# A change to a kernel

A Trainium2 kernel in Tile. Each change is traced through the code before it is run; then its result is given, and at the end why.

## The inputs

From the reference program:

~~~python
D_MODEL = 1024
BATCH = 1
SEQ = 1024
DEPTH = 1
DEC_BATCH = 8
DEC_SEQ = 1
PAST_LEN = 4096
PAGE_SIZE = 128
EXPAND = 2
D_MIX = EXPAND * D_MODEL
C_A = 3 * D_MIX // 8
HD_A = 64
H_A = C_A // HD_A
PATTERNS = ((128, 1), (512, 4), (2048, 16))
MAX_WINDOW = 2048
DIL_BLOCK = 128
C_B = D_MIX // 4
G_B = 8
SGU_CHUNK = 128
C_C = D_MIX - C_A - C_B
K_C = 128
H_C = C_C // K_C
V_C = C_C // H_C
HG_CHUNK = 16
SPLITS = (C_A,) * 4 + (C_B,) * 3 + (C_C,) * 4
N_IN = sum(SPLITS)
EPS = 1e-6
F32 = jnp.float32
kernel_name = 'hybrid_dilated_sgu_hgrn2_step'
_first_inputs = setup_inputs
_narrow_inputs = setup_inputs
_drawn_inputs = setup_inputs
def setup_inputs(seed: int = 0) -> dict:
    key = jax.random.key(seed)
    ks = jax.random.split(key, 18)
    nrm = jax.random.normal
    wbuf = min(MAX_WINDOW, PAST_LEN)
    return {
        'x_prompt': nrm(ks[0], (BATCH, SEQ, D_MODEL), F32),
        'x_sample': nrm(ks[1], (DEC_BATCH, DEC_SEQ, D_MODEL), F32),
        'cache_k': nrm(ks[2], (DEPTH, DEC_BATCH, wbuf, H_A, HD_A), F32),
        'cache_v': nrm(ks[3], (DEPTH, DEC_BATCH, wbuf, H_A, HD_A), F32),
        'state_hgrn': 0.5 * nrm(ks[4], (DEPTH, DEC_BATCH, H_C, K_C, V_C), F32),
        'norm_g': 1.0 + 0.02 * nrm(ks[5], (DEPTH, D_MODEL), F32),
        'w_in': nrm(ks[6], (DEPTH, D_MODEL, N_IN), F32) * D_MODEL ** -0.5,
        'q_norm_g': 1.0 + 0.02 * nrm(ks[7], (DEPTH, C_A), F32),
        'k_norm_g': 1.0 + 0.02 * nrm(ks[8], (DEPTH, C_A), F32),
        'sgu_ln_g': 1.0 + 0.02 * nrm(ks[9], (DEPTH, C_B), F32),
        'sgu_ln_b': 0.02 * nrm(ks[10], (DEPTH, C_B), F32),
        'sgu_w': nrm(ks[11], (DEPTH, G_B, SGU_CHUNK, SGU_CHUNK), F32) * SGU_CHUNK ** -0.5,
        'sgu_b': 0.02 * nrm(ks[12], (DEPTH, G_B, SGU_CHUNK), F32),
        'hgrn_lb_logits': 0.5 * nrm(ks[13], (DEPTH, C_C), F32),
        'hgrn_norm_g': 1.0 + 0.02 * nrm(ks[14], (DEPTH, C_C), F32),
        'w_out': nrm(ks[15], (DEPTH, D_MIX, D_MODEL), F32) * D_MIX ** -0.5,
    }
def setup_inputs(seed=0):
    import zlib
    import numpy as np
    out = dict(_first_inputs(seed))
    spreads = {}
    factors = {}
    for name, (base, spread) in spreads.items():
        noise = np.random.default_rng([zlib.crc32(name.encode()), seed]).standard_normal(out[name].shape)
        drawn = base * np.exp(spread * noise) if base else spread * noise
        out[name] = jnp.asarray(drawn.astype(out[name].dtype))
    for name, factor in factors.items():
        out[name] = (out[name] * factor).astype(out[name].dtype)
    return out
def setup_inputs(seed=0):
    out = dict(_narrow_inputs(seed))
    wider = {'q_norm_g': 12.0,
     'k_norm_g': 3.28,
     'sgu_ln_g': 3.24,
     'sgu_ln_b': 3.06,
     'sgu_b': 11.83,
     'hgrn_norm_g': 8.73}
    for name, times in wider.items():
        mean = out[name].mean()
        out[name] = (mean + times * (out[name] - mean)).astype(out[name].dtype)
    return out
def setup_inputs(seed=0):
    import zlib
    import numpy as np
    out = dict(_drawn_inputs(seed))
    spreads = {}
    factors = {'q_norm_g': 5.29}
    for name, (base, spread) in spreads.items():
        noise = np.random.default_rng([zlib.crc32(name.encode()), seed]).standard_normal(out[name].shape)
        drawn = base * np.exp(spread * noise) if base else spread * noise
        out[name] = jnp.asarray(drawn.astype(out[name].dtype))
    for name, factor in factors.items():
        out[name] = (out[name] * factor).astype(out[name].dtype)
    return out
~~~

## The kernel

This version passes the check below. Parts that the changes do not touch are left out, as marked.

~~~python
from contextlib import ExitStack
import numpy as np
import concourse.bass as bass
import concourse.tile as tile
from concourse import mybir
F32 = mybir.dt.float32
F32R = mybir.dt.float32r
BF16 = mybir.dt.bfloat16
U8 = mybir.dt.uint8
AF = mybir.ActivationFunctionType
ALU = mybir.AluOpType
AX = mybir.AxisListType
PSUM = bass.MemoryType.PSUM
DRAM = bass.MemoryType.DRAM
P = 128
D = 1024
KD = D // P
S = 1024
NT = S // P
NS = 8
L = S + NS
TC = L // 3
NW = 256
HA = 12
E = 64
CB = 512
HC = 6
EPS = 1e-6
WB = 2048
OFF_Q, OFF_K, OFF_V, OFF_AZ = 0, 768, 1536, 2304
OFF_BU, OFF_BV, OFF_BZ = 3072, 3584, 4096
OFF_CQ, OFF_CF, OFF_CI, OFF_CZ = 4608, 5376, 6144, 6912
LEVELS = (32, 8, 2)
RUNS = ((0, 1, 3), (3, 3, 1), (4, 2, 2))
NEG = -3.0e38
BIG = 3.0e38
LIM = 43.0
N_BIG, N_S2, N_S2B, N_PQ, N_W, N_WL, N_GT, N_RAW, N_E = 16, 6, 2, 5, 4, 4, 2, 6, 3
def _count(d):
    d = np.asarray(d)
    c = ((d >= 0) & (d <= 128)).astype(np.float32)
    c += ((d >= 0) & (d <= 512) & (d % 4 == 0))
    c += ((d >= 0) & (d <= 2048) & (d % 16 == 0))
    return c.astype(np.float32)
def shape_constants():
    i = np.arange(P)
    o = np.arange(NT)
    c = {}
    c["ident"] = np.eye(P, dtype=np.float32)
    tok = 4 * (i % 32) + i // 32
    cm = np.zeros((P, NT, P), np.float32)
# ... lines 52 to 59 left out
    for li, w in enumerate(LEVELS[1:]):
        for blk, (k, q) in enumerate(((0, 1), (1, 2), (2, 3), (1, 3), (0, 2), (0, 3))):
            t = (4 * w * np.arange(8 // w)[:, None] + q * w + np.arange(w)[None, :]).reshape(-1)
            o = 96 + 96 * li + 16 * blk
            lm[:, o:o + 16] = np.tile((i[:, None] % 32 // (4 * w) == t // (4 * w)) & (i[:, None] // w % 4 == k), 2)
# ... lines 65 to 75 left out
def hybrid_step(tc, ins, outs, parts=("A", "D", "B", "C", "O"), dbg=None):
# ... lines 77 to 81 left out
    def mm(out, lhsT, rhs, start, stop):
        nc.tensor.matmul(out, lhsT=lhsT, rhs=rhs, start=start, stop=stop)
    with tc.tile_pool(name="const", bufs=1) as cp, tc.tile_pool(name="sb", bufs=1) as sb, \
            tc.tile_pool(name="ps", bufs=1, space=PSUM) as pm:
        def wk(nm, shape=(P, L), dt=F32):
            return sb.tile(list(shape), dt, tag="big", name=nm, bufs=N_BIG)
        def inp(nm, shape=(P, L), dt=F32):
            return sb.tile(list(shape), dt, tag="big", name=nm, bufs=N_BIG)
        def s2(nm, dt=F32, shape=(P, 512)):
            return sb.tile(list(shape), dt, tag="s2", name=nm, bufs=N_S2)
        def ee(nm, shape=(P, 512), dt=F32):
            return sb.tile(list(shape), dt, tag="e", name=nm, bufs=N_E)
        def s2b(nm, dt=F32, shape=(P, 512)):
            return sb.tile(list(shape), dt, tag="s2b", name=nm, bufs=N_S2B)
        def pq(nm, shape=(P, 512), dt=F32):
            return sb.tile(list(shape), dt, tag="pq", name=nm, bufs=N_PQ)
        def small(nm, n, p=P, dt=F32, bufs=2, tag=None):
            return sb.tile([p, n], dt, tag=tag or f"sm{n}", name=nm, bufs=bufs)
        def psum(tag, nm, bufs, n=512):
            return pm.tile([P, n], F32, tag=tag, name=nm, bufs=bufs)
        def p_proj(nm):
            return psum("proj", nm, 2)
        def p_tr(nm):
            return psum("tr", nm, 1)
        def p_st(nm):
            return psum("st", nm, 4)
        def p_pv(nm):
            return psum("pv", nm, 1)
        def p_dk(nm):
            return psum("tr", nm, 1)
        def p_big(nm):
            return psum("st", nm, 4)
        tc.keep_in_program_order(nc.scalar.preload_act_table_set("natural_log_exp_and_others"))
        def gate(dst, ps, nm):
            t = small(nm, TC, tag="gt", bufs=N_GT)
            nc.vector.tensor_scalar(dst, ps, -LIM, None, ALU.max)
            nc.scalar.activation(t, dst, AF.Exp, scale=-1.0)
            nc.scalar.activation(t, t, AF.Ln, bias=1.0)
            nc.scalar.activation(t, t, AF.Exp, scale=-1.0)
            nc.vector.tensor_tensor(dst, dst, t, ALU.mult)
        def rstd(out, ss, scale, tmp, t2):
            nc.vector.tensor_scalar(tmp, ss, scale, EPS, ALU.mult, ALU.add)
            nc.scalar.activation(out, tmp, AF.Ln)
            nc.scalar.activation(out, out, AF.Exp, scale=-0.5)
            nc.vector.tensor_tensor(t2, out, out, ALU.mult)
            nc.vector.scalar_tensor_tensor(tmp, tmp, -0.5, t2, ALU.mult, ALU.mult)
            nc.vector.scalar_tensor_tensor(out, tmp, 1.5, out, ALU.add, ALU.mult)
        ident = cp.tile([P, P], F32, name="ident")
        nc.scalar.dma_start(ident, ins["ident"])
        ones = cp.tile([P, P], F32, name="ones")
        nc.gpsimd.memset(ones, 1.0)
        eps = cp.tile([P, 1], F32, name="eps")
        nc.vector.memset(eps, EPS)
        tiny = cp.tile([P, 1], F32, name="tiny")
        nc.vector.memset(tiny, 1.0e-37)
        ysT = cp.tile([P, 2 * KD, NS], F32, name="ysT")
# ... lines 138 to 140 left out
        def load_w(cols, nm):
            blk = []
            for i in range(KD // 2):
                hi = sb.tile([P, 2, NW], F32R, tag="whi", name=f"wh_{nm}_{i}", bufs=N_W)
                lo = sb.tile([P, 2, NW], F32R, tag="wlo", name=f"wl_{nm}_{i}", bufs=N_WL)
                raw = sb.tile([P, 2, NW], F32, tag="raw", name=f"wr_{nm}_{i}", bufs=N_RAW)
# ... lines 147 to 154 left out
        hs = cp.tile([P, KD, NS], F32, name="hs")
        h_t = [[sb.tile([P, 4, L], F32R, tag="h", name=f"h{w}{j}", bufs=4) for j in range(2)] for w in range(2)]
        def h_sl(w, k, sl):
            return h_t[w][k // 4][:, k % 4, sl]
# ... lines 159 to 191 left out
        def wsl(blk, k, a, b):
            hi, lo, _ = blk[k // 2]
            return hi[:, k % 2, a:b], lo[:, k % 2, a:b]
        def proj_nat(blk, t, out):
            for k in range(KD):
                whi, wlo = wsl(blk, k, 0, NW)
                sl = slice(t * P, (t + 1) * P)
                mm(out, h_sl(0, k, sl), whi, k == 0, False)
                mm(out, h_sl(0, k, sl), wlo, False, False)
                mm(out, h_sl(1, k, sl), whi, False, k == KD - 1)
        def rows8(ps, K, i0=0, n=None):
            n = n or len(K)
            for i, (rows, w) in enumerate(K, i0):
                g = 32 * (i % 4)
                mm(ps[g:g + NS, :NW], rows, w, i < 4, i >= n - 4)
        def add_groups(dst, ps):
            nc.scalar.copy(dst, ps[32:32 + NS, :NW])
            for g in (64, 96, 0):
                nc.vector.tensor_tensor(dst, ps[g:g + NS, :NW], dst, ALU.add)
        def proj_nat_s(blk, nm):
            ps = p_proj(f"pss_{nm}")
            rows8(ps, [(hs[:, k, :], blk[k // 2][2][:, k % 2, :]) for k in range(KD)])
            dst = small(f"sd_{nm}", NW, NS, tag="sdst")
            add_groups(dst, ps)
            return dst
        def proj_T(blk, a, c, out):
            for k in range(KD):
                whi, wlo = wsl(blk, k, a, a + P)
                sl = slice(c * TC, (c + 1) * TC)
                mm(out, whi, h_sl(0, k, sl), k == 0, False)
                mm(out, whi, h_sl(1, k, sl), False, False)
                mm(out, wlo, h_sl(0, k, sl), False, k == KD - 1)
        new_k, new_v = (outs[n][0, 0].rearrange("s h e -> s (h e)") for n in ("o_kp", "o_vp"))
        masks = sb.tile([P, 2, NT, P], BF16, tag="mask", name="masks", bufs=1)
# ... lines 226 to 229 left out
        qkg = cp.tile([P, 2, 6], F32, name="qkg")
# ... lines 231 to 272 left out
        def s_out(n):
            return outs[n][0, :, 0].rearrange("b h e -> b (h e)")
        VW = 2 * (E + 1)
        def v_proj(sp):
            blk = load_w([(OFF_V + sp * NW, NW)], f"v{sp}")
            st = proj_nat_s(blk, f"v{sp}")
            V = []
# ... lines 280 to 306 left out
        def v_far(p):
            vr = pq(f"vf{p}", (P, 4, P))
            nc.sync.dma_start(vr, v_d[:, p * P:(p + 1) * P].rearrange("(k r) c -> k r c", r=4))
            fh = ee(f"fh{p}", (P, 4, VW), F32R)
            fl = (pq if p % 2 else ee)(f"fl{p}", (P, 4, P), F32R)
            nc.gpsimd.memset(fh.rearrange("p t (h e) -> p t h e", h=2)[:, :, :, E].bitcast(F32), 1.0)
            hi = fh.rearrange("p a (h e) -> p a h e", h=2)[:, :, :, 0:E]
            src = vr.rearrange("p a (h e) -> p a h e", h=2)
            nc.scalar.copy(hi, src)
            nc.gpsimd.tensor_tensor(fl.rearrange("p a (h e) -> p a h e", h=2), src, hi.bitcast(F32), ALU.subtract)
            return fh, fl
        def az_proj(sp):
            blk = load_w([(OFF_AZ + sp * NW, NW)], f"az{sp}")
            Z = [inp(f"az{sp}_{j}") for j in range(2)]
            for j in range(2):
                for c in range(3):
                    ps = p_proj(f"paz{sp}_{j}_{c}")
                    proj_T(blk, j * P, c, ps[:, :TC])
                    gate(Z[j][:, c * TC:(c + 1) * TC], ps[:, :TC], f"azt{sp}_{j}_{c}")
                nc.scalar.copy(ysT[:, 2 * sp + j, :], Z[j][:, S:L])
            return Z
        def qk_layout(p, nats):
            T = {(n, h): wk(f"{n}{p}_{h}", (P if n in ("KK", "QQ") else E + 1, S), F32R)
# ... lines 330 to 356 left out
        GROUPS = ([[(0, 0, 4)], [(3, 3, 1), (1, 1, 3)], [(2, 2, 2)]],
                  [[(4, 4, 4)], None, [(7, 7, 1), (5, 5, 3)], [(6, 6, 2), (3, 4, 1)]])
        def attn_head(p, h, tiles, V, F, z):
# ... lines 360 to 362 left out
            for qc in range(2):
                M = small(f"M{p}_{h}_{qc}", 12, tag="M")
# ... lines 365 to 376 left out
                M = M[:, 8:12] if qc else M[:, 0:8:2]
# ... lines 378 to 382 left out
            for qc in range(2):
# ... lines 384 to 386 left out
                for gi, parts in enumerate(groups):
# ... lines 388 to 390 left out
                    if parts is None:
# ... lines 392 to 395 left out
                        o = 512
                    else:
                        for kb, q0, nb in parts:
                            qs = slice(q0 * P, (q0 + nb) * P)
                            c0 = (q0 - 4 * qc) * P
                            prods.append((slice(o, o + nb * P), slice(kb * P, (kb + 1) * P), [QQ[:, qs], Q1[:, qs]],
                                          vh[:, kb], vl[:, kb], lambda m, c0=c0, n=nb * P: pv[0:m, c0:c0 + n]))
                            o += nb * P
                    for cols, ks, (qa, qb), _, _, _ in prods:
                        mm(st[:, cols], KK[:, ks], qa, True, False)
                        mm(st[:, cols], K1[:, ks], qb, False, True)
                    plo = s2(f"pl{nm}", F32R)
                    nc.scalar.activation(st[:, :o], st[:, :o], AF.Exp)
                    if parts is None:
                        s3 = st.rearrange("p (r j) -> p r j", r=4)
                        nc.vector.scalar_tensor_tensor(s3, s3, BIG, cmask[:, None, 5 * P:6 * P].to_broadcast([P, 4, P]),
                                                       ALU.min, ALU.mult)
                    elif parts[-1][0] == 3:
                        for c, m in ((0, P), (2 * P, 2 * P)):
                            n = 2 * P - c // 2
                            nc.vector.scalar_tensor_tensor(st[:, c:c + n], st[:, c:c + n], BIG, cmask[:, m:m + n],
                                                           ALU.min, ALU.mult)
                    else:
                        m0 = P if len(parts) == 1 else 0
                        nc.vector.scalar_tensor_tensor(st[:, :o], st[:, :o], BIG, cmask[:, m0:m0 + o], ALU.min, ALU.mult)
                    phi = s2(f"ph{nm}", F32R)
                    nc.scalar.copy(phi[:, :o], st[:, :o])
                    nc.vector.tensor_tensor(plo[:, :o], st[:, :o], phi[:, :o].bitcast(F32), ALU.subtract)
                    for i, (cols, _, _, v, l, out) in enumerate(prods):
                        v1 = v[:, h * (E + 1):(h + 1) * (E + 1)]
                        mm(out(E + 1), v1, phi[:, cols], gi == 0 and i == 0, False)
                        mm(out(E), l[:, h * E:(h + 1) * E], phi[:, cols], False, False)
                        mm(out(E + 1), v1, plo[:, cols], False, gi == len(groups) - 1 and i == len(prods) - 1)
                r = slice(h * E, (h + 1) * E)
                cs = slice(qc * 512, qc * 512 + 512)
                nc.scalar.copy(den[qc][E + 32 * h:E + 32 * h + 1, :], pv[E:E + 1, :])
                zv = z[r, cs].rearrange("p (b i r) -> p b r i", b=4, r=4)
                nc.vector.tensor_tensor(zv, zv, pv4[0:E], ALU.mult)
        def attn_core(p, nats, V, z, tiles=None):
            tiles = tiles or qk_layout(p, nats)
            F = v_far(p)
            for h in range(2):
                attn_head(p, h, tiles[h], V, F, z)
            return p, z
        def normalise(p, z):
            for qc in range(2):
                cs = slice(qc * 512, qc * 512 + 512)
                pb = p_big(f"pb{p}_{qc}")
                mm(pb, sel, den[qc], True, True)
                nc.scalar.activation(pb, pb, AF.Ln)
                nc.scalar.activation(pb, pb, AF.Exp, scale=-1.0)
                zv = z[:, cs].rearrange("p (b i r) -> p b r i", b=4, r=4)
                nc.vector.tensor_tensor(zv, zv, pb.rearrange("p (b r i) -> p b r i", b=4, r=4), ALU.mult)
            nc.sync.dma_start(y_d[p * P:(p + 1) * P, :], z[:, :S])
# ... lines 450 to 454 left out
        def attention():
            done = None
            for sp in range(3):
# ... lines 458 to 461 left out
                V = v_proj(sp)
                Z = az_proj(sp)
# ... lines 464 to 469 left out
        osT = cp.tile([P, HC, NS], F32, name="osT")
        zsT = cp.tile([P, HC, NS], F32, name="zsT")
        gn = cp.tile([P, HC], F32, name="gn")
        tc.keep_in_program_order(nc.scalar.dma_start(gn, ins["hgrn_norm_g"][0].rearrange("(h v) -> v h", v=P)))
        lb = cp.tile([P, HC], F32, name="lb")
        lb1 = cp.tile([P, HC], F32, name="lb1")
# ... lines 476 to 485 left out
        def c_proj_qf(h):
            blk = load_w([(OFF_CQ + h * P, P), (OFF_CF + h * P, P)], f"cqf{h}")
            f, q, kk = inp(f"f{h}"), inp(f"q{h}"), inp(f"k{h}")
            for j, dst in ((1, kk), (0, q)):
                for c in range(3):
                    ps = p_proj(f"pc{h}_{j}_{c}")
                    proj_T(blk, j * P, c, ps[:, :TC])
                    cs = slice(c * TC, (c + 1) * TC)
                    if j == 0:
                        gate(q[:, cs], ps[:, :TC], f"qt{h}_{c}")
                    else:
                        nc.scalar.activation(kk[:, cs], ps[:, :TC], AF.Exp, scale=-1.0)
                if j == 1:
                    nc.vector.tensor_scalar(kk, kk, 2.0 ** 62, None, ALU.min)
                    nc.scalar.activation(f, kk, AF.Ln, bias=1.0)
                    nc.scalar.activation(f, f, AF.Exp, scale=-1.0)
                    for c in range(3):
                        cs = slice(c * TC, (c + 1) * TC)
                        t = small(f"ft{h}_{c}", TC, tag="gt", bufs=N_GT)
                        nc.vector.scalar_tensor_tensor(t, kk[:, cs], 1.0, f[:, cs], ALU.add, ALU.mult)
                        nc.vector.scalar_tensor_tensor(f[:, cs], t, 2.0, f[:, cs], ALU.subtract, ALU.mult)
            nc.vector.scalar_tensor_tensor(kk, kk, lb1[:, h:h + 1], f, ALU.mult, ALU.mult)
            nc.scalar.activation(f, f, AF.Identity, scale=lb1[:, h:h + 1], bias=lb[:, h:h + 1])
            qw = small(f"qs{h}", 5 * NS, tag="qs", bufs=2)
            nc.gpsimd.memset(qw[:, 3 * NS:], 0.0)
            qs = qw[:, 0:3 * NS].rearrange("p (a b) -> p a b", a=3)
            for i, x in enumerate((q, f, kk)):
                nc.scalar.copy(qs[:, i, :], x[:, S:L])
            return q, f, kk, qw
        def c_proj_i(hp):
            blk = load_w([(OFF_CI + hp * NW, NW)], f"ci{hp}")
            st = proj_nat_s(blk, f"ci{hp}")
            nc.sync.dma_start(qkv_d[3, :, hp * NW:(hp + 1) * NW], st)
            V = [inp(f"V{hp}_{j}", (P, NT, P)) for j in range(2)]
            for g in range(4):
                ps = p_proj(f"pi{hp}_{g}").rearrange("p (a b) -> p a b", a=2)
                for j in range(2):
                    proj_nat(blk, 2 * g + j, ps[:, j, :])
                for j in range(2):
                    nc.scalar.copy(V[j][:, 2 * g:2 * g + 2, :], ps[:, :, j * P:(j + 1) * P])
            return V
        def c_proj_z(hp):
            blk = load_w([(OFF_CZ + hp * NW, NW)], f"cz{hp}")
            Z = [inp(f"cz{hp}_{j}") for j in range(2)]
            for j in range(2):
                for c in range(3):
                    ps = p_proj(f"pcz{hp}_{j}_{c}")
                    proj_T(blk, j * P, c, ps[:, :TC])
                    gate(Z[j][:, c * TC:(c + 1) * TC], ps[:, :TC], f"czt{hp}_{j}_{c}")
            for j in range(2):
                nc.scalar.copy(zsT[:, 2 * hp + j, :], Z[j][:, S:L])
            return Z
        def levels(nm, b, q, f, G, H):
            T = []
            for li, w in enumerate(LEVELS):
                n = 64 // w
                t = s2(f"T{nm}_{li}", shape=(P, 640))
                K = t[:, 0:256]
                Q = t[:, 256:640].rearrange("p (b n w) -> p b n w", b=6, w=w)
                g3, h3 = (x[:, b].rearrange("p (n w) -> p n w", w=w) for x in (G, H))
                g4, q4 = (x[:, b].rearrange("p (n j w) -> p j n w", j=4, w=w) for x in (G, q))
                nc.vector.tensor_tensor(K.rearrange("p (n w) -> p n w", w=w), g3[:, :, w - 1:w].to_broadcast([P, 4 * n, w]),
                                        h3, ALU.subtract)
                nc.vector.tensor_tensor(Q[:, 0:3], g4[:, 1:4], g4[:, 0:3, :, w - 1:w].to_broadcast([P, 3, n, w]), ALU.subtract)
                nc.scalar.activation(t[:, 0:448], t[:, 0:448], AF.Exp)
                dec = small(f"dec{nm}_{li}", 2 * n, tag="dec").rearrange("p (j n) -> p j n", j=2)
                nc.scalar.copy(dec, Q[:, 0:2, :, w - 1])
                nc.vector.tensor_tensor(Q[:, 0:3], Q[:, 0:3], q4[:, 1:4], ALU.mult)
                nc.vector.tensor_tensor(Q[:, 3], Q[:, 2], dec[:, 1, :, None].to_broadcast([P, n, w]), ALU.mult)
                nc.vector.tensor_tensor(Q[:, 4:6], Q[:, 1:4:2], dec[:, 0:1, :, None].to_broadcast([P, 2, n, w]), ALU.mult)
                T.append((K.rearrange("p (c s) -> p c s", c=2), t[:, 256:640].rearrange("p (b c s) -> p c b s", b=6, c=2)))
            last = ee(f"T{nm}_q", (P, 8, 48))
            nc.scalar.copy(last[:, :, 0:32], q[:, b].rearrange("p (g s) -> p g s", s=32))
            nc.vector.tensor_tensor(last[:, :, 32:], *(x[:, b].rearrange("p (g n t) -> p g n t", g=8, t=2)[:, :, :, 1]
                                                       for x in (f, q)), ALU.mult)
            return T, last
        def c_head(h, q, f, kk, qw, V, z, At, lmask, dmask):
            G, eG, H = (wk(f"{n}{h}") for n in ("G", "eG", "H"))
            nc.scalar.activation(H[:, :S], kk[:, :S], AF.Ln, bias=tiny)
            nc.vector.tensor_scalar(G[:, :S], f[:, :S], 2.0 ** -63, None, ALU.max)
            nc.scalar.activation(G[:, :S], G[:, :S], AF.Ln)
            for c in range(NT):
                cs = slice(c * P, (c + 1) * P)
                nc.vector.tensor_tensor_scan(G[:, cs], ones, G[:, cs], 0.0, ALU.mult, ALU.add)
                if c % 4 == 3:
                    cs = slice((c - 3) * P, (c + 1) * P)
                    nc.vector.tensor_tensor(H[:, cs], G[:, cs], H[:, cs], ALU.subtract)
            nc.scalar.activation(eG[:, :S], G[:, :S], AF.Exp)
            eL = small(f"eL{h}", NT)
            nc.vector.tensor_copy(eL, eG[:, :S].rearrange("p (c s) -> p c s", s=P)[:, :, P - 1])
            G3 = G[:, :S].rearrange("p (c s) -> p c s", s=P)
            nc.vector.tensor_tensor(eG[:, :S], eG[:, :S], q[:, :S], ALU.mult)
            S0 = None
            for half in range(2):
                b = slice(half * 512, half * 512 + 512)
                pk = p_st(f"pk{h}_{half}")
                ki = ee(f"ki{h}_{half}")
                for c in range(4):
                    ks, g = slice(c * P, (c + 1) * P), 4 * half + c
                    nc.scalar.activation(ki[:, ks], H[:, g * P:(g + 1) * P], AF.Exp, scale=-1.0, bias=G3[:, g, P - 1:P])
                    nc.tensor.transpose(pk[:, ks], ki[:, ks], ident)
                kT = s2b(f"kT{h}_{half}")
                nc.scalar.copy(kT, pk)
                po = p_pv(f"po{h}_{half}")
                for c0 in (0, 2):
                    g0 = half * 4 + c0
                    T, last = levels(f"{h}_{g0}", slice(g0 * P, (g0 + 2) * P), q, f, G, H)
                    la = p_big(f"lv{h}_{g0}")
                    l0, l1, l2 = la[:, 0:192].rearrange("p (c x) -> p c x", c=2), la[:, 192:288], la[:, 288:384]
                    lt = la[:, 384:480].rearrange("p (c x) -> p c x", c=2)
                    ls2 = p_st(f"ls{h}_{g0}")[:, 0:256].rearrange("p (c v) -> p c v", c=2)
                    for c2 in range(2):
                        for r in range(3):
                            ks = slice(32 * r, 32 * r + 32)
                            K, Q = T[0]
                            for o, b0, n in ((0, 0, 1), (32, 4, 2)) if r == 0 else ((0, 0, 2), (64, 3, 1)) if r == 1 else ((0, 0, 3),):
                                mm(l0[ks, c2, o:o + 32 * n], K[:, c2, ks], Q[:, c2, b0:b0 + n, :], True, True)
                        for lv, (K, Q) in ((l1, T[1]), (l2, T[2])):
                            lv = lv.rearrange("p (b c x) -> p b c x", b=6, c=2)
                            for r in range(4):
                                ks = slice(32 * r, 32 * r + 32)
                                mm(lv[ks, :, c2, :], K[:, c2, ks], Q[:, c2, :, 8 * r:8 * r + 8], True, True)
                        g = g0 + c2
                        for r in range(4):
                            ks = slice(32 * r, 32 * r + 32)
                            mm(lt[ks, c2, :], kk[:, g * P + 32 * r:g * P + 32 * r + 32], last[:, 4 * c2 + r, :], True, True)
                        mm(ls2[:, c2, :], kT[:, (c0 + c2) * P:(c0 + c2 + 1) * P], V[:, g, :], True, True)
                    A, C = At[g0 // 2 % 2]
                    A3, C3 = A.rearrange("p (c s) -> p c s", c=2), C.rearrange("p (c s) -> p c s", c=2)
                    for w, lv, o in ((LEVELS[1], l1, 96), (LEVELS[2], l2, 192)):
                        C4 = C.rearrange("p (n j w) -> p j n w", j=4, w=w)
                        for blk, j, nb in RUNS:
                            d = lv[:, 16 * blk:16 * (blk + nb)].rearrange("p (j n w) -> p j n w", j=nb, w=w)
                            m = lmask[:, o + 16 * blk:o + 16 * (blk + nb)].rearrange("p (j n w) -> p j n w", j=nb, w=w)
                            nc.vector.copy_predicated(C4[:, j:j + nb], m.bitcast(U16), d)
# ... lines 621 to 649 left out
        def to_columns(rows, nm):
            sb_ = pq(f"{nm}s", (P, 2, P))
            nc.scalar.copy(sb_, rows[:, 0:256].rearrange("p (a b) -> p a b", a=2))
            pt = p_tr(nm)
            for i in range(2):
                nc.tensor.transpose(pt[:, i * P:(i + 1) * P], sb_[:, i, :], ident)
            return pt[:, 0:256].rearrange("p (b c) -> p b c", c=32)
        def c_step(h, q, f, kk, qw):
            qs = qw[:, 0:3 * NS].rearrange("p (a b) -> p a b", a=3)
            pd = p_tr(f"pd{h}")
            for b4 in range(2):
                bs = slice(4 * b4, 4 * b4 + 4)
                vb, ss = (pq(f"{n}{h}_{b4}", (P, 4, P)) for n in ("vb", "ss"))
                nc.sync.dma_start(vb, qkv_d[3, bs, h * P:(h + 1) * P].partition_broadcast(P))
                nc.sync.dma_start(ss, st_in[h][:, bs])
                nc.vector.tensor_tensor(vb, vb, qs[:, 2, bs, None].to_broadcast([P, 4, P]), ALU.mult)
                nc.vector.tensor_tensor(ss, ss, qs[:, 1, bs, None].to_broadcast([P, 4, P]), ALU.mult)
                nc.vector.tensor_tensor(ss, ss, vb, ALU.add)
                nc.sync.dma_start(st_new[h][:, bs], ss)
                for b_ in range(4):
                    b = 4 * b4 + b_
                    mm(pd[32 * b_:32 * b_ + 32, b4 * P:(b4 + 1) * P], qw[:, b:b + 32], ss[:, b_, :], True, True)
            nc.scalar.copy(osT[:, h, :], to_columns(pd, f"pdt{h}s")[:, :, 0])
        def hgrn():
            cm = sb.tile([P, 1024], F32, tag="mask", name="cmat", bufs=1)
            lmask, dmask = cm[:, 640:856].bitcast(BF16), cm[:, 856:872].bitcast(BF16)
            nc.gpsimd.dma_start(lmask, ins["lmask"])
            nc.gpsimd.dma_start(dmask, ins["dmask"])
            nc.gpsimd.memset(cm[:, 512:640], 0.0)
            At = [(cm[:, 256 * j:256 * j + 256], cm[:, 512 + 64 * j:576 + 64 * j]) for j in range(2)]
            for hp in range(3):
                V = c_proj_i(hp)
                a = c_proj_qf(2 * hp)
                Z = c_proj_z(hp)
                c_head(2 * hp, *a, V[0], Z[0], At, lmask, dmask)
                c_step(2 * hp, *a)
                decode(2 * hp)
                a = c_proj_qf(2 * hp + 1)
                c_head(2 * hp + 1, *a, V[1], Z[1], At, lmask, dmask)
                c_step(2 * hp + 1, *a)
                decode(2 * hp + 1)
            n = HC * NS
            sq = pq("ssq", (P, n))
            nc.scalar.activation(sq, osT.rearrange("p h b -> p (h b)"), AF.Square)
            pn = p_tr("pns")
            mm(pn[:, :n], ones, sq, True, True)
            nc.scalar.activation(sq, pn[:, :n], AF.Ln, scale=1.0 / P, bias=eps)
            nc.scalar.activation(sq, sq, AF.Exp, scale=-0.5)
            nc.vector.tensor_tensor(osT, osT, sq.rearrange("p (h b) -> p h b", b=NS), ALU.mult)
            nc.vector.tensor_tensor(osT, osT, gn[:, :, None].to_broadcast([P, HC, NS]), ALU.mult)
            nc.vector.tensor_tensor(ysT[:, 10:16, :], osT, zsT, ALU.mult)
        def sgu():
            triu = small("triu", P, bufs=1, tag="kg")
            nc.scalar.dma_start(triu, ins["triu"])
            wn = wk("wn", (P, 8, P))
            nc.scalar.dma_start(wn, ins["sgu_w"][0].rearrange("g t s -> t g s"))
            for j in range(2):
# ... lines 707 to 709 left out
                g4 = slice(4 * j, 4 * j + 4)
                nc.vector.tensor_tensor(wn[:, g4, :], ps, triu[:, None, :].to_broadcast([P, 4, P]), ALU.mult)
            lnw = small("lnw", 8, tag="M").rearrange("p (a c) -> p a c", a=2)
            nc.scalar.dma_start(lnw[:, 0, :], ins["sgu_ln_g"][0].rearrange("(c p) -> p c", p=P))
            nc.scalar.dma_start(lnw[:, 1, :], ins["sgu_ln_b"][0].rearrange("(c p) -> p c", p=P))
            bT = s2("bT", shape=(P, 4, P))
            for g in range(8):
                nc.scalar.dma_start(bT[(g % 2) * E:(g % 2) * E + E, g // 2, :],
                                    ins["sgu_b"][:, g, :].partition_broadcast(E)[:, 0, :])
            rs = p_tr("rs").rearrange("p (a b) -> p a b", a=4)
            for hf in range(2):
                mm(rs[hf * E:(hf + 1) * E], ones[:, 0:E], wn[:, hf:8:2, :], True, True)
            for ct in range(4):
                nc.vector.scalar_tensor_tensor(bT[:, ct, :], rs[:, ct, :], lnw[:, 1, ct:ct + 1], bT[:, ct, :], ALU.mult, ALU.add)
            vraw = [inp(f"vraw{g}", (P, 2, CB)) for g in range(4)]
            v_s = s2b("v_s", shape=(NS, CB))
            st6 = small("st6", NT * 12, bufs=1, tag="dsc").rearrange("p (t a b) -> p t a b", t=NT, a=2)
            for j in range(2):
# ... lines 728 to 768 left out
            U = []
# ... lines 770 to 800 left out
        for nm in ("dcnt",):
            cns[nm] = cp.tile(list(ins[nm].shape), F32, name=nm)
            tc.keep_in_program_order(nc.scalar.dma_start(cns[nm], ins[nm]))
        def decode(p):
            ROWS = ((P, 1920, 1), (96, 1536, 4), (96, 0, 16))
            ch = slice(p * P, (p + 1) * P)
            def dk(nm, shape=(P, 4, P)):
                return pq(nm, shape)
            def rows(cache, new, bb, nm):
                for kind, (n, r0, step) in enumerate(ROWS):
                    t = dk(f"{nm}{p}_{bb}_{kind}")
                    src = cache[0].rearrange("b r h e -> r b (h e)")[r0:r0 + n * step, 4 * bb:4 * bb + 4, ch]
                    nc.sync.dma_start(t[0:n], src[0:n * step:step])
                    if kind == 1:
                        nc.sync.dma_start(t[n:n + 1], new[None, 4 * bb:4 * bb + 4, ch])
                        n += 1
                    yield kind, n, t
            scw = small(f"dsc{p}", 138, bufs=1, tag="dsc").rearrange("p (k a) -> p k a", k=3)
            sc = scw[:, :, 0:16]
            nc.gpsimd.memset(sc, NEG)
            nc.gpsimd.memset(scw[:, :, 16:], 0.0)
            for bb in range(2):
                qb = dk(f"dqb{p}_{bb}")
                nc.sync.dma_start(qb, qkv_d[0, 4 * bb:4 * bb + 4, ch].partition_broadcast(P))
                for kind, n, t in rows(ins["cache_k"], qkv_d[1], bb, "dk"):
                    nc.vector.tensor_tensor(t[0:n], t[0:n], qb[0:n], ALU.mult)
                    nc.vector.tensor_reduce(sc[0:n, kind, 8 * bb:8 * bb + 8], t[0:n].rearrange("p b (h e) -> p (b h) e", e=E),
                                            AX.X, ALU.add)
            mx = small(f"dmx{p}", 32, bufs=1, tag="dmx")
            nc.vector.tensor_reduce(mx[:, 0:16], sc.rearrange("p k a -> p a k"), AX.X, ALU.max)
            pt = p_dk(f"pmx{p}")
            nc.tensor.transpose(pt[0:16, 0:P], mx[:, 0:16], ident)
            mb = small(f"dmb{p}", P + 1, 16, bufs=1, tag="row")
            nc.vector.tensor_reduce(mb[:, P:], pt[0:16, 0:P], AX.X, ALU.max)
            nc.vector.tensor_copy(mb[:, 0:P], mb[:, P:].to_broadcast([16, P]))
            pt2 = p_dk(f"pmb{p}")
            nc.tensor.transpose(pt2[:, 0:16], mb[:, 0:P], ident[0:16, 0:16])
            nc.vector.tensor_tensor(sc, sc, pt2[:, None, 0:16].to_broadcast([P, 3, 16]), ALU.subtract)
            nc.scalar.activation(sc, sc, AF.Exp)
            nc.vector.tensor_tensor(sc, sc, cns["dcnt"][:, :, None].to_broadcast([P, 3, 16]), ALU.mult)
            nc.vector.tensor_reduce(mx[:, 16:32], sc.rearrange("p k a -> p a k"), AX.X, ALU.add)
            pd = p_dk(f"pdn{p}")
            mm(pd[:, 0:16], ones, mx[:, 16:32], True, True)
            nc.vector.reciprocal(mx[:, 16:32], pd[:, 0:16])
            pa = p_dk(f"pda{p}")
            for bb in range(2):
                for kind, n, t in rows(ins["cache_v"], qkv_d[2], bb, "dv"):
                    for b in range(4):
                        mm(pa[32 * b:32 * b + 32, bb * P:(bb + 1) * P], scw[0:n, kind, 8 * bb + 2 * b:8 * bb + 2 * b + 32],
                           t[0:n, b, :], kind == 0, kind == 2)
            pt = to_columns(pa, f"pdt{p}")
            for h in range(2):
                r = slice(h * E, (h + 1) * E)
                nc.vector.tensor_tensor(mx[r, 0:NS], pt[r, :, h], mx[r, 16 + h:32:2], ALU.mult)
            nc.vector.tensor_tensor(ysT[:, p, :], ysT[:, p, :], mx[:, 0:NS], ALU.mult)
        def out_proj(U):
            w_o = ins["w_out"][0].rearrange("(k p) n -> p k n", p=P)
            y_p, y_s = outs["o_yp"][0], outs["o_ys"].rearrange("b o d -> (b o) d")
            KO = 2 * KD
            order = [0, 1, 2, 3, 4, 5, 10, 11, 12, 13, 14, 15, 6, 7, 8, 9]
            def load_wo(nb):
                W = []
                if nb % 2:
                    wh, wl = (sb.tile([P, KO, NW], F32R, tag="h", name=f"wo{n}{nb}", bufs=4) for n in "hl")
                for i in range(8):
                    if nb % 2:
                        hi, lo = wh[:, 2 * i:2 * i + 2, :], wl[:, 2 * i:2 * i + 2, :]
                    else:
                        if i % 2 == 0:
                            wh, wl = (wk(f"wo{n}{nb}_{i}", (P, 4, NW), F32R) for n in "hl")
                        hi, lo = (w[:, 2 * (i % 2):2 * (i % 2) + 2, :] for w in (wh, wl))
                    raw = sb.tile([P, 2, NW], F32, tag="raw", name=f"wro_{nb}_{i}", bufs=N_RAW)
                    k0 = order[2 * i]
                    nc.sync.dma_start(raw, w_o[:, k0:k0 + 2, nb * NW:(nb + 1) * NW])
                    nc.scalar.copy(hi, raw)
                    (nc.vector if nb else nc.gpsimd).tensor_tensor(lo, raw, hi.bitcast(F32), ALU.subtract)
                    W += [(hi[:, j, :], lo[:, j, :], raw[:, j, :]) for j in range(2)]
                return W
            y_v = y_d.rearrange("(k p) s -> p k s", p=P)
            YT = [s2(f"y{i}", shape=(P, 4, P)) if i < 6 else ee(f"y{i}", (P, 4, P)) for i in range(8)]
            for i, y in enumerate(YT):
                nc.sync.dma_start(y, y_v[:, 4 * (i % 3):4 * (i % 3) + 4, (i // 3) * P:(i // 3 + 1) * P])
            W0 = load_wo(0)
            yb = [sb.tile([P, 8, 4, P], F32, tag="h", name=f"yb{j}", bufs=4) for j in range(2)]
            for a, b in ((8, 9), (9, 12), (12, 15), (15, 16), (16, 18), (18, 21), (21, 24)):
                o, ts_ = (a - 8) % 8, slice(a // 3 * P, (a // 3 + 1) * P)
                y = yb[(a - 8) // 8]
                nc.sync.dma_start(y[:, o:o + b - a].rearrange("p a k s -> p (a k) s"),
                                  y_v[:, 4 * (a % 3):4 * (a % 3) + 4 * (b - a), ts_])
                YT += [y[:, o + c] for c in range(b - a)]
            def out_s(nb, ps):
                cs = slice(nb * NW, (nb + 1) * NW)
                xr, xq = (small(f"x{n}{nb}", NW, NS, tag="sdst") for n in "sq")
                nc.sync.dma_start(xr, x_s[:, cs])
                add_groups(xq, ps)
                nc.vector.tensor_tensor(xr, xr, xq, ALU.add)
                nc.sync.dma_start(y_s[:, cs], xr)
            W = W0
            for nb in range(4):
# ... lines 900 to 902 left out
                for t in range(NT):
# ... lines 904 to 907 left out
                    K = []
                    for piece in range(4):
                        yh = sb.tile([P, 4, P], F32R, tag="whi", name=f"yh{nb}_{t}_{piece}", bufs=N_W)
                        yl = sb.tile([P, 4, P], F32R, tag="wlo", name=f"yl{nb}_{t}_{piece}", bufs=N_WL)
# ... lines 912 to 934 left out
                W = Wn
# ... lines 936 to 939 left out
        if "B" in parts:
            U = sgu()
        if "O" in parts:
            out_proj(U)
_INS = ["x_prompt", "x_sample", "cache_k", "cache_v", "state_hgrn", "norm_g", "w_in", "q_norm_g", "k_norm_g",
        "sgu_ln_g", "sgu_ln_b", "sgu_w", "sgu_b", "hgrn_lb_logits", "hgrn_norm_g", "w_out"]
_OUTS = [("o_yp", (1, 1024, 1024)), ("o_ys", (8, 1, 1024)), ("o_kp", (1, 1, 1024, 12, 64)),
         ("o_vp", (1, 1, 1024, 12, 64)), ("o_ks", (1, 8, 1, 12, 64)), ("o_vs", (1, 8, 1, 12, 64)),
         ("o_sgu", (1, 8, 1, 512)), ("o_hp", (1, 1, 6, 128, 128)), ("o_hs", (1, 8, 6, 128, 128))]
def kernel(**inputs):
# ... lines 950 to 955 left out
    ins = {n: nc.dram_tensor(f"in_{n}_dram", a.shape, mybir.dt.from_np(a.dtype), kind="ExternalInput").ap()
           for n, a in data.items()}
    outs = {n: nc.dram_tensor(f"out_{n}_dram", s, F32, kind="ExternalOutput").ap() for n, s in _OUTS}
# ... lines 959 to 963 left out
~~~

## The check

Each version is built for the chip and then run in the instruction-level simulator with its race detector on. The run must end, and the outputs must be finite and agree with the reference within bounds. A version can fail by a data race, a semaphore race, a deadlock, NaN or inf, wrong values, a read of memory that it has not written, or a refusal by the build. The simulator fills memory that was never written with NaN and refuses most reads of bytes that still belong to an earlier tile. Tile gives a tile its slot at its first write; tiles of one tag take their slots in the order in which the code first writes them, while other ready work may be reordered; a deadlock over slots is found when the kernel is built.

## Change 1, to the kernel above

~~~diff
--- before.py
+++ after.py
@@ -35,7 +35,7 @@
 NEG = -3.0e38
 BIG = 3.0e38
 LIM = 43.0
-N_BIG, N_S2, N_S2B, N_PQ, N_W, N_WL, N_GT, N_RAW, N_E = 16, 6, 2, 5, 4, 4, 2, 6, 3
+N_BIG, N_S2, N_S2B, N_PQ, N_W, N_WL, N_GT, N_RAW, N_E = 16, 3, 2, 5, 4, 4, 2, 6, 3
 def _count(d):
     d = np.asarray(d)
     c = ((d >= 0) & (d <= 128)).astype(np.float32)
@@ -404,7 +404,8 @@
                     for cols, ks, (qa, qb), _, _, _ in prods:
                         mm(st[:, cols], KK[:, ks], qa, True, False)
                         mm(st[:, cols], K1[:, ks], qb, False, True)
-                    plo = s2(f"pl{nm}", F32R)
+                    pl2 = s2(f"pl{nm}", F32R, (P, 2, 512))
+                    plo, phi = pl2[:, 0], pl2[:, 1]
                     nc.scalar.activation(st[:, :o], st[:, :o], AF.Exp)
                     if parts is None:
                         s3 = st.rearrange("p (r j) -> p r j", r=4)
@@ -418,7 +419,6 @@
                     else:
                         m0 = P if len(parts) == 1 else 0
                         nc.vector.scalar_tensor_tensor(st[:, :o], st[:, :o], BIG, cmask[:, m0:m0 + o], ALU.min, ALU.mult)
-                    phi = s2(f"ph{nm}", F32R)
                     nc.scalar.copy(phi[:, :o], st[:, :o])
                     nc.vector.tensor_tensor(plo[:, :o], st[:, :o], phi[:, :o].bitcast(F32), ALU.subtract)
                     for i, (cols, _, _, v, l, out) in enumerate(prods):
@@ -535,40 +535,42 @@
             for j in range(2):
                 nc.scalar.copy(zsT[:, 2 * hp + j, :], Z[j][:, S:L])
             return Z
-        def levels(nm, b, q, f, G, H):
+        def levels(nm, b, q, G, H):
             T = []
             for li, w in enumerate(LEVELS):
-                n = 64 // w
-                t = s2(f"T{nm}_{li}", shape=(P, 640))
-                K = t[:, 0:256]
-                Q = t[:, 256:640].rearrange("p (b n w) -> p b n w", b=6, w=w)
+                n = P // w
+                t = s2(f"T{nm}_{li}", shape=(P, 1280))
+                K = t[:, 0:512]
+                Q = t[:, 512:1280].rearrange("p (b n w) -> p b n w", b=6, w=w)
                 g3, h3 = (x[:, b].rearrange("p (n w) -> p n w", w=w) for x in (G, H))
                 g4, q4 = (x[:, b].rearrange("p (n j w) -> p j n w", j=4, w=w) for x in (G, q))
                 nc.vector.tensor_tensor(K.rearrange("p (n w) -> p n w", w=w), g3[:, :, w - 1:w].to_broadcast([P, 4 * n, w]),
                                         h3, ALU.subtract)
                 nc.vector.tensor_tensor(Q[:, 0:3], g4[:, 1:4], g4[:, 0:3, :, w - 1:w].to_broadcast([P, 3, n, w]), ALU.subtract)
-                nc.scalar.activation(t[:, 0:448], t[:, 0:448], AF.Exp)
-                dec = small(f"dec{nm}_{li}", 2 * n, tag="dec").rearrange("p (j n) -> p j n", j=2)
+                nc.scalar.activation(t[:, 0:896], t[:, 0:896], AF.Exp)
+                dec = small(f"dec{nm}_{li}", 2 * n, tag="dec", bufs=1).rearrange("p (j n) -> p j n", j=2)
                 nc.scalar.copy(dec, Q[:, 0:2, :, w - 1])
                 nc.vector.tensor_tensor(Q[:, 0:3], Q[:, 0:3], q4[:, 1:4], ALU.mult)
                 nc.vector.tensor_tensor(Q[:, 3], Q[:, 2], dec[:, 1, :, None].to_broadcast([P, n, w]), ALU.mult)
                 nc.vector.tensor_tensor(Q[:, 4:6], Q[:, 1:4:2], dec[:, 0:1, :, None].to_broadcast([P, 2, n, w]), ALU.mult)
-                T.append((K.rearrange("p (c s) -> p c s", c=2), t[:, 256:640].rearrange("p (b c s) -> p c b s", b=6, c=2)))
+                T.append((K.rearrange("p (c s) -> p c s", c=4), t[:, 512:1280].rearrange("p (b c s) -> p c b s", b=6, c=4)))
+            return T
+        def lasts(nm, b, q, f):
             last = ee(f"T{nm}_q", (P, 8, 48))
             nc.scalar.copy(last[:, :, 0:32], q[:, b].rearrange("p (g s) -> p g s", s=32))
             nc.vector.tensor_tensor(last[:, :, 32:], *(x[:, b].rearrange("p (g n t) -> p g n t", g=8, t=2)[:, :, :, 1]
                                                        for x in (f, q)), ALU.mult)
-            return T, last
-        def c_head(h, q, f, kk, qw, V, z, At, lmask, dmask):
+            return last
+        def c_head(h, q, f, kk, qw, V, z, At, lmask, dmask, rmask):
             G, eG, H = (wk(f"{n}{h}") for n in ("G", "eG", "H"))
             nc.scalar.activation(H[:, :S], kk[:, :S], AF.Ln, bias=tiny)
             nc.vector.tensor_scalar(G[:, :S], f[:, :S], 2.0 ** -63, None, ALU.max)
             nc.scalar.activation(G[:, :S], G[:, :S], AF.Ln)
-            for c in range(NT):
-                cs = slice(c * P, (c + 1) * P)
-                nc.vector.tensor_tensor_scan(G[:, cs], ones, G[:, cs], 0.0, ALU.mult, ALU.add)
-                if c % 4 == 3:
-                    cs = slice((c - 3) * P, (c + 1) * P)
+            for c in range(0, NT, 2):
+                cs = slice(c * P, (c + 2) * P)
+                nc.vector.tensor_tensor_scan(G[:, cs], rmask, G[:, cs], 0.0, ALU.mult, ALU.add)
+                if c % 4 == 2:
+                    cs = slice((c - 2) * P, (c + 2) * P)
                     nc.vector.tensor_tensor(H[:, cs], G[:, cs], H[:, cs], ALU.subtract)
             nc.scalar.activation(eG[:, :S], G[:, :S], AF.Exp)
             eL = small(f"eL{h}", NT)
@@ -587,9 +589,10 @@
                 kT = s2b(f"kT{h}_{half}")
                 nc.scalar.copy(kT, pk)
                 po = p_pv(f"po{h}_{half}")
+                T = levels(f"{h}_{half}", b, q, G, H)
                 for c0 in (0, 2):
                     g0 = half * 4 + c0
-                    T, last = levels(f"{h}_{g0}", slice(g0 * P, (g0 + 2) * P), q, f, G, H)
+                    last = lasts(f"{h}_{g0}", slice(g0 * P, (g0 + 2) * P), q, f)
                     la = p_big(f"lv{h}_{g0}")
                     l0, l1, l2 = la[:, 0:192].rearrange("p (c x) -> p c x", c=2), la[:, 192:288], la[:, 288:384]
                     lt = la[:, 384:480].rearrange("p (c x) -> p c x", c=2)
@@ -599,12 +602,12 @@
                             ks = slice(32 * r, 32 * r + 32)
                             K, Q = T[0]
                             for o, b0, n in ((0, 0, 1), (32, 4, 2)) if r == 0 else ((0, 0, 2), (64, 3, 1)) if r == 1 else ((0, 0, 3),):
-                                mm(l0[ks, c2, o:o + 32 * n], K[:, c2, ks], Q[:, c2, b0:b0 + n, :], True, True)
+                                mm(l0[ks, c2, o:o + 32 * n], K[:, c0 + c2, ks], Q[:, c0 + c2, b0:b0 + n, :], True, True)
                         for lv, (K, Q) in ((l1, T[1]), (l2, T[2])):
                             lv = lv.rearrange("p (b c x) -> p b c x", b=6, c=2)
                             for r in range(4):
                                 ks = slice(32 * r, 32 * r + 32)
-                                mm(lv[ks, :, c2, :], K[:, c2, ks], Q[:, c2, :, 8 * r:8 * r + 8], True, True)
+                                mm(lv[ks, :, c2, :], K[:, c0 + c2, ks], Q[:, c0 + c2, :, 8 * r:8 * r + 8], True, True)
                         g = g0 + c2
                         for r in range(4):
                             ks = slice(32 * r, 32 * r + 32)
@@ -662,9 +665,10 @@
                 vb, ss = (pq(f"{n}{h}_{b4}", (P, 4, P)) for n in ("vb", "ss"))
                 nc.sync.dma_start(vb, qkv_d[3, bs, h * P:(h + 1) * P].partition_broadcast(P))
                 nc.sync.dma_start(ss, st_in[h][:, bs])
-                nc.vector.tensor_tensor(vb, vb, qs[:, 2, bs, None].to_broadcast([P, 4, P]), ALU.mult)
-                nc.vector.tensor_tensor(ss, ss, qs[:, 1, bs, None].to_broadcast([P, 4, P]), ALU.mult)
-                nc.vector.tensor_tensor(ss, ss, vb, ALU.add)
+                for b_ in range(4):
+                    b = 4 * b4 + b_
+                    nc.scalar.activation(vb[:, b_], vb[:, b_], AF.Copy, scale=qs[:, 2, b:b + 1])
+                    nc.vector.scalar_tensor_tensor(ss[:, b_], ss[:, b_], qs[:, 1, b:b + 1], vb[:, b_], ALU.mult, ALU.add)
                 nc.sync.dma_start(st_new[h][:, bs], ss)
                 for b_ in range(4):
                     b = 4 * b4 + b_
@@ -676,16 +680,19 @@
             nc.gpsimd.dma_start(lmask, ins["lmask"])
             nc.gpsimd.dma_start(dmask, ins["dmask"])
             nc.gpsimd.memset(cm[:, 512:640], 0.0)
+            rmask = cm[:, 872:1000].bitcast(BF16)
+            nc.gpsimd.memset(rmask, 1.0)
+            nc.gpsimd.memset(rmask.rearrange("p (c s) -> p c s", c=2)[:, :, 0:1], 0.0)
             At = [(cm[:, 256 * j:256 * j + 256], cm[:, 512 + 64 * j:576 + 64 * j]) for j in range(2)]
             for hp in range(3):
                 V = c_proj_i(hp)
                 a = c_proj_qf(2 * hp)
                 Z = c_proj_z(hp)
-                c_head(2 * hp, *a, V[0], Z[0], At, lmask, dmask)
+                c_head(2 * hp, *a, V[0], Z[0], At, lmask, dmask, rmask)
                 c_step(2 * hp, *a)
                 decode(2 * hp)
                 a = c_proj_qf(2 * hp + 1)
-                c_head(2 * hp + 1, *a, V[1], Z[1], At, lmask, dmask)
+                c_head(2 * hp + 1, *a, V[1], Z[1], At, lmask, dmask, rmask)
                 c_step(2 * hp + 1, *a)
                 decode(2 * hp + 1)
             n = HC * NS
@@ -712,7 +719,7 @@
             lnw = small("lnw", 8, tag="M").rearrange("p (a c) -> p a c", a=2)
             nc.scalar.dma_start(lnw[:, 0, :], ins["sgu_ln_g"][0].rearrange("(c p) -> p c", p=P))
             nc.scalar.dma_start(lnw[:, 1, :], ins["sgu_ln_b"][0].rearrange("(c p) -> p c", p=P))
-            bT = s2("bT", shape=(P, 4, P))
+            bT = wk("bT", (P, 4, P))
             for g in range(8):
                 nc.scalar.dma_start(bT[(g % 2) * E:(g % 2) * E + E, g // 2, :],
                                     ins["sgu_b"][:, g, :].partition_broadcast(E)[:, 0, :])
@@ -877,7 +884,7 @@
                     W += [(hi[:, j, :], lo[:, j, :], raw[:, j, :]) for j in range(2)]
                 return W
             y_v = y_d.rearrange("(k p) s -> p k s", p=P)
-            YT = [s2(f"y{i}", shape=(P, 4, P)) if i < 6 else ee(f"y{i}", (P, 4, P)) for i in range(8)]
+            YT = [s2(f"y{i}", shape=(P, 2, 4, P))[:, j] for i in range(3) for j in range(2)] + [ee(f"y{i}", (P, 4, P)) for i in (6, 7)]
             for i, y in enumerate(YT):
                 nc.sync.dma_start(y, y_v[:, 4 * (i % 3):4 * (i % 3) + 4, (i // 3) * P:(i // 3 + 1) * P])
             W0 = load_wo(0)
~~~

### Trace

1. The hunks in order.
- `N_S2` goes from 6 to 3 (tag "s2").
- In attention, one "s2" tile `pl2` of (P, 2, 512) F32R replaces the separate `plo` and `phi`.
- `levels` now works on 512 columns, with an "s2" tile of 1280 and `dec` at `bufs=1`. `lasts` is split out on tag "e".
- `c_head` gains `rmask`, scans 256 columns at a time, and calls `levels` once per half. The matmuls index `c0 + c2`.
- `c_step` uses per-row `AF.Copy` with a scale, plus `scalar_tensor_tensor`.
- `hgrn` builds `rmask` in `cm[:, 872:1000]`.
- In `sgu`, `bT` moves from "s2" to "big".
- In `out_proj`, `YT` is a comprehension over `i in range(3)` and `j in range(2)` that calls `s2` with shape (P, 2, 4, P).

2. Space of tag "s2". Before, the largest tile was 640 × 4 = 2560 bytes, times 6, which is 15360 per partition. After, the largest is 1280 × 4 = 5120 bytes, times 3, also 15360. `pl2` is 4096 bytes and the y tile is 2 × 4 × 128 × 4 = 4096, so both fit. `dec` held at most 64 elements × 2 bufs. It now holds 2 × 64 = 128 elements × 1. The printed sums do not grow.

3. Attention pair. Does either half of `pl2` get read before it is written? `nc.scalar.copy(phi[:, :o], st[:, :o])` writes half 1, then the subtract writes `plo[:, :o]`, and the matmuls read `phi[:, cols]` and `plo[:, cols]` with cols inside 0..o. The tile's first write is now the `phi` copy. One tile per group with three slots leaves up to three groups in flight, and each tile is released after its own group's matmuls. No circular need arises in the printed lines. Some of `attn_head` is left out.

4. `levels` indices. For w = 32, n = 4: K has 512 columns, viewed as 16 blocks of 32, and `4 * n` = 16 agrees. Q has 768 columns = 6 × 4 × 32. For w = 8, n = 16: 6 × 16 × 8 = 768. For w = 2, n = 64: 6 × 64 × 2 = 768. The Exp covers 512 + 3 × 128 = 896, which is K and Q[0:3], all written by the two subtracts. Q[3] is then made from Q[2], and Q[4:6] from Q[1] and Q[3], with `dec` rows of n entries. The view `(b c s) -> p c b s` with c = 4 gives s = 32 per chunk, matching 128/(4w) blocks of w. With c0 = 0 and c2 = 0, chunk 0 is read; with c0 = 2 and c2 = 1, chunk 3 is read. In half 1, `b` starts at 512, and the local index again runs 0..3. These indices are right.

5. "s2" slots in `c_head`. One half has three T tiles live through both c0 trips, filling all three slots. Half 1's T tiles wait for half 0's last matmuls, which need none of half 1's tiles. Does anything else in the c0 loop take an "s2" slot? Lines 621 to 649 are left out, so this stays undecided. With `dec` at one buffer, each level's `dec` is read by two multiplies before the next level's copy. That serialises the levels but forms no cycle.

6. `rmask`. `cm` has 1024 columns. `lmask` takes 640:856, `dmask` 856:872, `rmask` 872:1000, which is 128 words or 256 bf16. The `At` areas end at 640. The two memsets run on GpSimd over the same partitions, and Tile orders them one after the other and before the later VectorE read. The scan state is rmask·state + G: columns 0 and 128 have 0, which restarts the sum per chunk. G is at least ln(2^-63) ≈ -43.7, so a sum is at least about -5600, finite, and 0 × state makes no NaN. The output stays fp32. The H subtract runs at c = 2 and 6, over columns 0:512 and 512:1024, after both scans of each. This agrees with the former c = 3 and 7.

7. `c_step`. Is `AF.Copy` with `scale=qs[:, 2, b:b + 1]` legal? The Trainium skill's ScalarE page gives scale as an immediate or a [128,1] pointer operand. `qs` was written by `nc.scalar.copy(qs[:, i, :], ...)`. The next operation computes ss·f + vb, equal to the removed three operations. The store of `ss` and the matmuls follow by data dependence. Sound.

8. `bT` on "big". It is written by DMA, then by `scalar_tensor_tensor`. It takes one of 16 slots for part of `sgu`. The printed holders there are `wn`, `bT` and four `vraw`, which is six. The rest of `sgu` is left out, so the total cannot be formed.

9. `YT`. How many tiles does `[s2(f"y{i}", shape=(P, 2, 4, P))[:, j] for i in range(3) for j in range(2)]` create? The call to `s2` sits in the element expression, so it runs for every (i, j):
- (0,0), (0,1), (1,0), (1,1), (2,0), (2,1).

That is six calls of `sb.tile`, hence six separate tiles of 4096 bytes, each with only its half j written. Two halves of one tile were evidently meant, but `YT[0]` and `YT[1]` are different tiles both named "y0". Six tiles contend for `N_S2` = 3 slots. The half that is never written is never read, so NaN does not come from this.

10. Slots by hand. `nc.sync.dma_start(y, ...)` runs for i = 0, 1, 2 and takes the three slots once earlier users release them. For i = 3, the first write needs a fourth slot, so it waits for the release of `YT[0]`, `YT[1]` or `YT[2]`. A release depends on all accessors of that tile.

11. When do those accessors end? `YT` totals 8 + 16 = 24 entries, three per t for `t in range(NT)`. The load index `i // 3` is the token block and `i % 3` the group of four k. So entries 0 to 2 serve t = 0, and 3 to 5 serve t = 1. The loop is `for nb in range(4)`, with new `yh{nb}_{t}_{piece}` and `yl` tiles per nb, t and piece. The lines that fill them (912 to 934) are left out. Still, each nb forms its own output columns and has its own four pieces per t, and apart from `U` the only loaded source for them is `YT`. On that reading, `YT[0]` is last used at nb = 3, t = 0.

12. Can the scheduler run nb = 3, t = 0 first, to free the slot? The `yh` tiles share tag "whi" with `N_W` = 4 and are first written in code order. The ones for nb = 0, t = 1 come before those for nb = 3, t = 0, and need `YT[3]`. So `YT[3]` waits for the release of `YT[0]`, which waits for nb = 3, t = 0, which waits for nb = 0, t = 1, which waits for `YT[3]`. The cycle closes. The old code had six slots for the six tiles, so no wait existed there.

13. Weighing. The index changes in `levels`, the scan mask and `c_step` hold. Steps 5 and 8 stay open only in lines left out. The six-tile, three-slot wait in `out_proj` does not depend on timing, since no order of ready work frees a slot. The remaining doubt is whether the unseen fill lines read `YT` in every nb. The forecast is that the build finds a deadlock over "s2" slots before anything is simulated.

Verdict before the run: it deadlocks (chance of passing: 5 in 100).

### Result

The version deadlocked.

~~~text
DeadlockException: Deadlock detected!
Tile y1_13297 (needed by I-13305, InstDMACopy from kernel.py::889) is waiting for a slot of tag 's2' of pool 'sb' (bufs=3); all of that tag's slots are held by y0_13294, y0_13295, y1_13296.
Tile xr0_6_13857 (needed by I-13858, InstDMACopy from kernel.py::914) is waiting for a slot of tag 'pq' of pool 'sb' (bufs=5); all of that tag's slots are held by xr0_1_13472, xr0_2_13549, xr0_3_13626, xr0_4_13703, xr0_5_13780.
Tile woh2_4_14081 (needed by I-14085, InstTensorCopy from kernel.py::882) is waiting for a slot of tag 'big' of pool 'sb' (bufs=16); all of that tag's slots are held by u0_0_12410, u0_1_12411, u1_0_12852, u1_1_12853, woh0_0_13310, woh0_2_13320, woh0_4_13330, woh0_6_13340, woh2_0_14061, woh2_2_14071, wol0_0_13311, wol0_2_13321, wol0_4_13331, wol0_6_13341, wol2_0_14062, wol2_2_14072.
Tile wro_3_2_14737 (needed by I-14738, InstDMACopy from kernel.py::881) is waiting for a slot of tag 'raw' of pool 'sb' (bufs=6); all of that tag's slots are held by wro_2_4_14083, wro_2_5_14087, wro_2_6_14093, wro_2_7_14097, wro_3_0_14729, wro_3_1_14733.
Tile woh3_14727 (needed by I-14731, InstTensorCopy from kernel.py::882) is waiting for a slot of tag 'h' of pool 'sb' (bufs=4); all of that tag's slots are held by woh1_13359, wol1_13360, yb0_13350, yb1_13351.
If the tiles on a line above must be live at the same time, raise bufs= for their tag or give some of them another tag.
  line 966, in kernel: with tile.TileContext(nc, schedule_with_timeline_sim=True) as tc:
~~~

## Trying a fix

Steps 9 to 12 found this fault. The message agrees: the three slots of tag 's2' are held by y0_13294, y0_13295 and y1_13296, and y1_13297, the fourth of six tiles, waits. A repair can supply one tile for each pair of halves, three in all.

~~~diff
--- before.py
+++ after.py
@@ -885,5 +885,6 @@
                 return W
             y_v = y_d.rearrange("(k p) s -> p k s", p=P)
-            YT = [s2(f"y{i}", shape=(P, 2, 4, P))[:, j] for i in range(3) for j in range(2)] + [ee(f"y{i}", (P, 4, P)) for i in (6, 7)]
+            YT = [y[:, j] for y in [s2(f"y{i}", shape=(P, 2, 4, P)) for i in range(3)] for j in range(2)]
+            YT += [ee(f"y{i}", (P, 4, P)) for i in (6, 7)]
             for i, y in enumerate(YT):
                 nc.sync.dma_start(y, y_v[:, 4 * (i % 3):4 * (i % 3) + 4, (i // 3) * P:(i // 3 + 1) * P])
~~~

The inner list now calls `s2` three times, and each tile gives two entries of `YT`, so three slots hold all six blocks and none waits for a release. Each half is 2048 bytes and is filled by its own DMA; the order of the entries is unchanged. The other waits named in the message follow from the first. The remaining risk is a fault that the build stop hid: left-out lines 621 to 649 may use an "s2" slot, or the new scan or activation forms may be refused. Chance of passing: 84 in 100.

The patched version passed the check.

The run confirms the build, the order of tiles and the values in the simulator; the patched version was not run on a chip. The patch cures the fault for the check and gives up no printed part of the change. The forecast's "none waits for a release" is too wide: the three tiles may still wait for earlier "s2" users, but no longer for one another. No hunk was tested alone.

## Why change 1 failed

A tag's tiles share its `bufs` slots, and a tile's first write needs a free one; the message states this, and the counts come from the code. Before the change the list also made six "s2" tiles, but `N_S2` = 6 protected them. That the tiles are read again in each `nb` is likely, since the reading lines are left out. The lines for `pq`, `big`, `raw` and `h` are likely the pile-up behind this wait.

On a chip. The build stops while the instructions are being ordered, so no program exists and nothing reaches a chip.

The trace in hindsight. The forecast before the first run was right. Step 9 decided it by counting the calls of `s2`, and step 10 named the very wait that was printed. Steps 11 and 12 rest on left-out lines for the reads in each `nb`. The message fits them: the listed `pq` holders begin at `xr0_1`, so `xr0_0` seems to be done with, yet both `y0` tiles stay held.

The doubts of steps 5 and 8 are settled by the patched version, which differs from the failing one only in how `YT` is built: three "s2" slots suffice in `c_head`, and `bT` fits on "big".

To carry over. When a change lowers a tag's `bufs`, count the allocation calls at each user of the tag. A tile call in the element expression of a comprehension with two `for` clauses runs once per inner trip, and tiles that must be live at the same time each need their own slot.
